# A change to a kernel

A Trainium2 kernel in raw Bass. Each change is traced through the code before it is run; then its result is given, and at the end why.

## The inputs

From the reference program:

~~~python
D_MODEL = 1024
BATCH = 1
SEQ = 512
DEPTH = 2
N_MIXERS = 2
N_GDN_LAYERS = (DEPTH + 1) // 2
N_DIFF_LAYERS = DEPTH // 2
GDN_HEADS = 8
GDN_DK = 128
GDN_DV = 128
GDN_QK = GDN_HEADS * GDN_DK
GDN_V = GDN_HEADS * GDN_DV
GDN_CONV = 4
GDN_CHUNK = 64
GDN_IN = 2 * GDN_QK + 2 * GDN_V + 2 * GDN_HEADS
DIFF_HEADS = 8
DIFF_HD = D_MODEL // (2 * DIFF_HEADS)
DIFF_IN = 3 * D_MODEL
DIFF_Q_BLOCK = 128
ROPE_THETA = 10000.0
FFN_HIDDEN = 2816
FFN_CONV = 3
DEEPNORM_ALPHA = (2.0 * DEPTH) ** 0.25
DEEPNORM_BETA = (8.0 * DEPTH) ** -0.25
LN_EPS = 1e-5
RMS_EPS = 1e-6
kernel_name = "hybrid_gdn_diffattn_convffn_deepnorm"
_drawn_inputs = setup_inputs
def setup_inputs(seed: int = 0) -> dict:
    key = jax.random.key(seed)
    ks = jax.random.split(key, 24)
    f32 = jnp.float32
    nrm = lambda k, shape, s: jax.random.normal(k, shape, f32) * s
    x = jax.random.normal(ks[0], (BATCH, SEQ, D_MODEL), f32)
    offset = jax.random.randint(ks[1], (BATCH, 1), 0, 4096, dtype=jnp.int32)
    positions = offset + jnp.arange(SEQ, dtype=jnp.int32)[None, :]
    ng, nd = N_GDN_LAYERS, N_DIFF_LAYERS
    conv_ch = 2 * GDN_QK + GDN_V
    dt = jnp.exp(jax.random.uniform(ks[2], (ng, GDN_HEADS), f32, math.log(1e-3), math.log(1e-1)))
    return {
        "x": x,
        "positions": positions,
        "gdn_w_in": nrm(ks[3], (ng, D_MODEL, GDN_IN), D_MODEL ** -0.5),
        "gdn_conv_w": nrm(ks[4], (ng, GDN_CONV, conv_ch), GDN_CONV ** -0.5),
        "gdn_a_log": jnp.log(jax.random.uniform(ks[5], (ng, GDN_HEADS), f32, 1.0, 16.0)),
        "gdn_dt_bias": dt + jnp.log(-jnp.expm1(-dt)),
        "gdn_norm_w": 1.0 + nrm(ks[6], (ng, GDN_DV), 0.02),
        "gdn_w_out": nrm(ks[7], (ng, GDN_V, D_MODEL), GDN_V ** -0.5 * DEEPNORM_BETA),
        "diff_w_in": nrm(ks[8], (nd, D_MODEL, DIFF_IN), D_MODEL ** -0.5),
        "diff_lam_q1": nrm(ks[9], (nd, DIFF_HD), 0.1),
        "diff_lam_k1": nrm(ks[10], (nd, DIFF_HD), 0.1),
        "diff_lam_q2": nrm(ks[11], (nd, DIFF_HD), 0.1),
        "diff_lam_k2": nrm(ks[12], (nd, DIFF_HD), 0.1),
        "diff_subln_w": 1.0 + nrm(ks[13], (nd, 2 * DIFF_HD), 0.02),
        "diff_w_out": nrm(ks[14], (nd, D_MODEL, D_MODEL), D_MODEL ** -0.5 * DEEPNORM_BETA),
        "ffn_w_up": nrm(ks[15], (DEPTH, D_MODEL, 2 * FFN_HIDDEN), D_MODEL ** -0.5),
        "ffn_conv_w": nrm(ks[16], (DEPTH, FFN_CONV, 2 * FFN_HIDDEN), FFN_CONV ** -0.5),
        "ffn_conv_b": nrm(ks[17], (DEPTH, 2 * FFN_HIDDEN), 0.01),
        "ffn_w_down": nrm(ks[18], (DEPTH, FFN_HIDDEN, D_MODEL), FFN_HIDDEN ** -0.5 * DEEPNORM_BETA),
        "ln_mix_g": 1.0 + nrm(ks[19], (DEPTH, D_MODEL), 0.02),
        "ln_mix_b": nrm(ks[20], (DEPTH, D_MODEL), 0.01),
        "ln_ffn_g": 1.0 + nrm(ks[21], (DEPTH, D_MODEL), 0.02),
        "ln_ffn_b": nrm(ks[22], (DEPTH, D_MODEL), 0.01),
    }
def setup_inputs(seed=0):
    import zlib
    import numpy as np
    out = dict(_drawn_inputs(seed))
    spreads = {}
    factors = {'gdn_norm_w': 24.165,
     'diff_lam_q1': 34.724,
     'diff_lam_k1': 50.096,
     'diff_lam_k2': 33.04,
     'diff_subln_w': 24.876,
     'ffn_conv_b': 8.0,
     'ln_mix_b': 3.1,
     'ln_ffn_b': 3.054,
     'diff_lam_q2': 8.0}
    for name, (base, spread) in spreads.items():
        noise = np.random.default_rng([zlib.crc32(name.encode()), seed]).standard_normal(out[name].shape)
        drawn = base * np.exp(spread * noise) if base else spread * noise
        out[name] = __import__('jax').numpy.asarray(drawn.astype(out[name].dtype))
    for name, factor in factors.items():
        out[name] = (out[name] * factor).astype(out[name].dtype)
    return out
~~~

## The kernel

This version passes the check below. Parts that the changes do not touch are left out, as marked.

~~~python
from contextlib import ExitStack
import itertools
import math
import numpy as np
import concourse.bass as bass
from concourse import mybir
F32 = mybir.dt.float32
F32R = mybir.dt.float32r
BF16 = mybir.dt.bfloat16
I32 = mybir.dt.int32
ALU = mybir.AluOpType
ACT = mybir.ActivationFunctionType
AX = mybir.AxisListType
ds = bass.ds
P = 128
T = 512
NT = T // P
D = 1024
KT = D // P
HEADS = 8
PAIRS = HEADS // 2
HD = 64
FFN = 2816
JT = FFN // P
DEPTH = 2
ALPHA = (2.0 * DEPTH) ** 0.25
LN_EPS = 1e-5
# ... lines 28 to 34 stand in the diff
WS = 4
# ... lines 36 to 42 stand in the diff
             [(0, 1), (2, 3), (4, 5), (6, 7)]]
TURN_BANKS = [OUT_BANKS[1], OUT_BANKS[0], OUT_BANKS[1], OUT_BANKS[2]]
UP_BANKS = [(0, 1, 2, 3), (0, 1, 4, 5)]
POOL_TB = 2
C_GDN_IN = 0
C_GDN_OUT = C_GDN_IN + 4 * HEADS
# ... lines 49 to 61 left out
def numbered(keys):
    return {k: i + 1 for i, k in enumerate(keys)}, len(keys)
LV = [f"{k}{s}" for s in LEVELS for k in ("P", "T", "TT") if (k, s) != ("T", LEVELS[-1])]
PE_AT, PE_N = numbered(["kk", "qk", "kt", "lt", "vt"] + LV
                       + ["v0", "w", "S0", "v1", "S1", "v2", "S2", "v3", "o", "ms"])
DVE_AT, DVE_N = numbered(["L", "T0a", "T0", "A", "Rw", "kd", "Rv"] + LV + ["S0", "S1", "S2", "o1", "og", "hi", "lo"])
# ... lines 68 to 83 left out
def build(nc, a):
    ctx = ExitStack()
    with ctx:
        def sb(name, shape, dt=F32):
            return ctx.enter_context(nc.sbuf_tensor(name, shape, dt))
        def sem(name):
            return ctx.enter_context(nc.semaphore(name))
# ... lines 91 to 98 left out
        u_hi = sb("u_hi", [P, JT, T], F32R)
        u_lo = sb("u_lo", [P, JT, T], F32R)
# ... lines 101 to 104 left out
        ident = sb("ident", [P, P])
        upto = sb("upto", [P, P])
        after = sb("after", [P, P])
# ... lines 108 to 110 left out
        mean_h = sb("mean_h", [P, P])
# ... lines 112 to 130 left out
        std = sb("std", [P, NT])
# ... lines 132 to 135 left out
        def place(region, slot, name, shape, dt=F32):
            return nc.alloc_sbuf_tensor_at(name, shape, dt, offset=free_at[region] + slot * slot_bytes)
# ... lines 138 to 142 left out
        from_mid = place("uh0", 5, "from_mid", [P, P])
        gcol_t = place("uh0", 7, "gcol_t", [P, P])
        ang, turns = place("y", 4, "ang", [P, T]), place("y", 5, "turns", [P, T])
        pos_i = place("y", 6, "pos_i", [P, T], I32)
        lamp = place("y", 7, "lamp", [P, 2, HD])
        acc_a = place("y", 0, "acc_a", [P, 2, T])
        acc_b = place("y", 2, "acc_b", [P, 2, T])
        qT, kT, vT, gT = ([place("y", 4 * e + i, f"{n}T{e}", [P, T]) for e in BOTH] for i, n in enumerate("qkvg"))
        sq_q = place("uh", 13, "sq_q", [P, T])
        sq_k = place("ul", 13, "sq_k", [P, T])
        sq_qk = [sq_q, sq_k]
        def pair(name, slot, shape=(P, NT, P)):
            return [place("uh", slot, f"{name}0", list(shape)), place("ul", slot, f"{name}1", list(shape))]
        PB, ROW, KD, ER, DT, DD, LT, TM, TT, RW, RV, QD = (pair(n, i) for i, n in enumerate(
            ["PB", "ROW", "KD", "ER", "DT", "DD", "LT", "TM", "TT", "RW", "RV", "QD"]))
        WN, AT, LM = ROW, DT, DD
        S_V = pair("SV", 12, (P, 2, P))
        v_tok = place("y", 0, "v_tok", [P, NT, D])
        qk_raw = [place("uh", i, f"qk_raw{i}", [P, T]) for i in range(2)]
        rope1 = [place("uh", 2 + i, f"rope1{i}", [P, T]) for i in range(2)]
        rope2 = [place("uh", 4 + i, f"rope2{i}", [P, T]) for i in range(2)]
        qr = place("uh", 6, "qr", [P, T])
        kr = place("uh", 8, "kr", [P, T])
        vh = place("uh", 9, "vh", [P, NT, P])
        Eb = [[place("ul", 2 * i + c, f"Eb{i}{c}", [P, T]) for c in range(2)] for i in range(2)]
# ... lines 168 to 174 stand in the diff
        gdn_lo = [place("uh", 4 * i + 2, f"gdn_lo{i}", [P, SLOT], F32R) for i in range(3)] + [
            place("y", 2, "gdn_lo3", [P, SLOT], F32R)]
        att_hi = [place("y", 0, "att_hi0", [P, SLOT], F32R), place("y", 4, "att_hi1", [P, SLOT], F32R),
                  place("uh", 0, "att_hi2", [P, SLOT], F32R), place("uh", 4, "att_hi3", [P, SLOT], F32R)]
        att_lo = [place("y", 2, "att_lo0", [P, SLOT], F32R), place("y", 6, "att_lo1", [P, SLOT], F32R),
                  place("uh", 2, "att_lo2", [P, SLOT], F32R), place("uh", 11, "att_lo3", [P, SLOT], F32R)]
        def chunk_at(c):
            for base, hi, lo in ((C_GDN_OUT, gdn_hi, gdn_lo), (C_ATT_OUT, att_hi, att_lo)):
                if base + WS <= c < base + HEADS:
                    return hi[c - base - WS], lo[c - base - WS]
            return w_hi[:, c % WS, :], w_lo[:, c % WS, :]
        bank = [ctx.enter_context(nc.psum_tensor(f"bank{i}", [P, T], F32)) for i in range(8)]
        def X(e, i):
            return bank[2 + 3 * e + i]
        raw_loaded = [sem(f"raw_loaded{i}") for i in range(RAW)]
        hi_ready, lo_ready, chunk_done = sem("hi_ready"), sem("lo_ready"), sem("chunk_done")
        bank_read = [sem("bank_read0"), sem("bank_read1")]
        x_loaded = [sem(f"x_loaded{i}") for i in range(NT)]
        params_loaded, rope_loaded, stored = sem("params_loaded"), sem("rope_loaded"), sem("stored")
        wab_loaded, wab_zero, gb_loaded = sem("wab_loaded"), sem("wab_zero"), sem("gb_loaded")
        rows_stored, row_loaded = sem("rows_stored"), sem("row_loaded")
        masks_ready, eps_ready = sem("masks_ready"), sem("eps_ready")
        turned = sem("turned")
        x_split = sem("x_split")
        x_hi_ready = sem("x_hi_ready")
        vec_turned, vec_ready = sem("vec_turned"), sem("vec_ready")
        ab_psum, ab_dve, ab_act = sem("ab_psum"), sem("ab_dve"), sem("ab_act")
        rope_dve, rope_act = sem("rope_dve"), sem("rope_act")
        lam_dve, lam_act = sem("lam_dve"), sem("lam_act")
        in_act, in_dve, in_sums = sem("in_act"), sem("in_dve"), sem("in_sums")
        d_pe, d_dve, d_act, d_pool = sem("d_pe"), sem("d_dve"), sem("d_act"), sem("d_pool")
        tb_done, ln_act, ln_dve, ln_pool = sem("tb_done"), sem("ln_act"), sem("ln_dve"), sem("ln_pool")
        f_act, f_dve = sem("f_act"), sem("f_dve")
        v_psum, v_out = sem("v_psum"), sem("v_out")
# ... lines 209 to 215 stand in the diff
            eng.wait_ge(bank_read[r % 2], half_t + 2)
        def wait_done(eng, stage, tb, half):
            kind, count = DONE[stage, tb, half]
            eng.wait_ge(tb_done if kind == "half" else chunk_done, count)
        def fcw(l, j, t):
            return vec[:, l, ds(j * 2 * JT + t, 1)] if j < 2 else vec[:, 2, ds(l * 2 * JT + t, 1)]
        def fcb(l, t):
            return vec[:, 3, ds(l * 2 * JT + t, 1)]
        def gcw(j, t):
            return vec[:, 4, ds(j * 24 + t, 1)]
# ... lines 226 to 228 left out
        att_w = small[:, 5:6]
        bias_rms = eps[:, 0:1]
        bias_ln = eps[:, 1:2]
        bias_rms_small = eps[:, 2:3]
# ... lines 233 to 235 left out
        def tile_of(w, col):
            return w[:, ds(col, P)].rearrange("(k p) n -> p k n", p=P)
        def split_hi(act, base, it, r):
# ... lines 239 to 242 left out
            nc.scalar.activation(w_hi[:, s, :], raw[:, (base + r) % RAW, :], ACT.Copy).then_inc(hi_ready, 1)
        def split_lo(dve, base, it, r):
            s = (base + r) % WS
            dve.wait_ge(hi_ready, base + WS * it + r + 1)
            nc.vector.tensor_tensor(w_lo[:, s, :], raw[:, (base + r) % RAW, :], w_hi[:, s, :].bitcast(F32),
                                    ALU.subtract).then_inc(lo_ready, 1)
        def hold_hi(act, c, free):
            act.wait_ge(raw_loaded[c % RAW], 16 * (c // RAW + 1))
            act.wait_ge(*free)
            nc.scalar.activation(chunk_at(c)[0][:, :], raw[:, c % RAW, :], ACT.Copy).then_inc(hi_ready, 1)
        def hold_lo(dve, c):
            dve.wait_ge(hi_ready, c + 1)
            hi, lo = chunk_at(c)
            nc.vector.tensor_tensor(lo[:, :], raw[:, c % RAW, :], hi[:, :].bitcast(F32),
                                    ALU.subtract).then_inc(lo_ready, 1)
# ... lines 258 to 373 left out
        def _(pool):
            m = [0]
            def made(ins):
                m[0] += 1
                ins.then_inc(masks_ready, 1)
# ... lines 379 to 421 left out
            with pool.Fori(0, PAIRS) as it:
                for e in BOTH:
# ... lines 424 to 428 left out
                    pool.wait_ge(in_dve, 1 + ID_N * h + ID["q norm"])
                    nc.gpsimd.tensor_tensor(QD[e][:, :, :], qT[e][:, :].rearrange("p (n t) -> p n t", n=NT),
                                            ER[e][:, :, :], ALU.mult).then_inc(d_pool, 1)
                    pool.wait_ge(d_dve, D_DVE0 + h * DVE_N + DVE_AT["A"])
                    nc.gpsimd.tensor_tensor(AT[e][:, :, :], AT[e][:, :, :], rep(upto[:, :]),
                                            ALU.mult).then_inc(d_pool, 1)
                    pool.wait_ge(d_act, from_act + ACT_AT["LT"])
                    nc.gpsimd.tensor_tensor(TT[e][:, :, :], LT[e][:, :, :], rep(level1T[:, :]),
                                            ALU.mult).then_inc(d_pool, 1)
# ... lines 438 to 470 left out
        def _(act):
            def hi(j, tb):
# ... lines 473 to 485 left out
            nc.scalar.activation(wab_hi[:, :, 0:2 * HEADS], w_ab[:, :, :], ACT.Copy).then_inc(wab_act, 1)
# ... lines 487 to 492 left out
            nc.scalar.activation(abT[0:2 * HEADS, :], bank[2][0:2 * HEADS, :], ACT.Copy).then_inc(abT_act, 1)
# ... lines 494 to 500 left out
            nc.scalar.activation(z, z, ACT.Exp, scale=-1.0).then_inc(ab_act, 1)
            nc.scalar.activation(ab[:, 1, :, HEADS:], b_in, ACT.Exp, scale=-1.0).then_inc(ab_act, 1)
            act.wait_ge(ab_act, 1)
            nc.scalar.activation(z, z, ACT.Ln, bias=ones[:, 0:1]).then_inc(ab_act, 1)
            nc.scalar.activation(heads_row[:, 0, :], heads_row[:, 0, :], ACT.Exp).then_inc(ab_act, 1)
            act.wait_ge(ab_dve, 5)
            nc.scalar.activation(b_in, ab[:, 1, :, HEADS:], ACT.Ln).then_inc(ab_act, 1)
            act.wait_ge(ab_psum, 6)
            nc.scalar.activation(bege[:, :, :], bank[2][:, 64:96].rearrange("p (n h) -> p n h", n=NT),
                                 ACT.Exp).then_inc(ab_act, 1)
            nc.scalar.activation(kdecs[:, :, :], bank[2][:, 96:128].rearrange("p (n h) -> p n h", n=NT),
                                 ACT.Exp).then_inc(ab_act, 1)
            act.wait_ge(lam_dve, 2)
            nc.scalar.activation(small[:, 2:4], small[:, 0:2], ACT.Exp).then_inc(lam_act, 1)
            def tap(h, r):
                act.wait_ge(chunk_done, 4 * h + r + 1)
                act.wait_ge(in_act, 1 + IA_N * h + (IA["q silu"] if r == 3 else 0))
                nc.scalar.activation(scr[:, r % 2, :], bank[r % 2][:, :], ACT.Copy,
                                     scale=gcw(3, (r - 1) * 8 + h)).then_inc(in_act, 1)
            def silu(h, e, r):
# ... lines 521 to 523 left out
                if r < 3:
                    act.wait_ge(in_act, 1 + IA_N * h + IA["qk"[r - 1] + " silu"])
                    nc.scalar.activation(sq_qk[r - 1][:, :], dst[:, :], ACT.Square).then_inc(in_act, 1)
            def norm_ln(h, e, i):
                act.wait_ge(in_sums, 2 * h + i + 1)
                nc.scalar.activation(sq_qk[i][:, :], X(e, i)[:, :], ACT.Ln, bias=bias_rms).then_inc(in_act, 1)
            def norm_exp(h, i):
                act.wait_ge(in_act, 1 + IA_N * h + IA["qk"[i] + " ln"])
                nc.scalar.activation(sq_qk[i][:, :], sq_qk[i][:, :], ACT.Exp, scale=-0.5).then_inc(in_act, 1)
            def step(h, e, more):
# ... lines 534 to 539 left out
                for dst, col, sign, key in ((DD, neg_col, 1.0, "DDr"), (DT, gcol, -1.0, "DTr")):
                    for n in range(NT):
                        ins = nc.scalar.activation(dst[e][:, n, :], ROW[e][:, n, :], ACT.Relu,
                                                   bias=col[:, n, ds(h, 1)], scale=sign)
                    ins.then_inc(d_act, 1)
                for dst, key in ((DD, "DDr"), (DT, "DTr")):
                    act.wait_ge(d_act, 1 + h * ACT_N + ACT_AT[key])
                    nc.scalar.activation(dst[e][:, :, :], dst[e][:, :, :], ACT.Exp, scale=-1.0).then_inc(d_act, 1)
                for n in range(NT):
                    ins = nc.scalar.activation(ER[e][:, n, :], ROW[e][:, n, :], ACT.Exp, bias=gmid[:, n, ds(h, 1)])
                ins.then_inc(d_act, 1)
                silu(h, e, 3)
                pe("lt")
                nc.scalar.activation(LT[e][:, :, :], v3(X(e, 0)), ACT.Copy).then_inc(d_act, 1)
# ... lines 554 to 566 left out
                nc.scalar.activation(S_V[e][:, 1, :], X(e, 1)[:, 0:P], ACT.Copy).then_inc(d_act, 1)
                pe("w")
                nc.scalar.activation(WN[e][:, :, :], v3(X(e, 0)), ACT.Copy, scale=-1.0).then_inc(d_act, 1)
                if more:
                    silu(h + 1, 1 - e, 2)
                for n in range(1, NT):
                    pe(f"v{n}")
                    nc.scalar.activation(S_V[e][:, 1, :], X(e, 1)[:, n * P:(n + 1) * P], ACT.Copy).then_inc(d_act, 1)
# ... lines 575 to 577 left out
                nc.scalar.activation(PB[e][:, :, :].rearrange("p n t -> p (n t)"), X(e, 2)[:, :],
                                     ACT.Square).then_inc(d_act, 1)
# ... lines 580 to 584 left out
                nc.scalar.activation(rms, X(e, 0)[:, :], ACT.Ln, bias=bias_rms).then_inc(d_act, 1)
# ... lines 586 to 589 left out
                nc.scalar.activation(rms, rms, ACT.Exp, scale=-0.5).then_inc(d_act, 1)
            split_hi(act, C_GDN_IN, 0, 3)
            act.wait_ge(ab_psum, 7)
            nc.scalar.activation(gcol_t[0:NT * HEADS, :], bank[2][0:NT * HEADS, 192:192 + P], ACT.Copy).then_inc(ab_act, 1)
# ... lines 594 to 610 left out
            def deviation(i, tb):
                act.wait_ge(ln_dve, LN_N * i + LN["mv", tb])
                nc.scalar.activation(std[:, tb:tb + 1], mv[:, tb, 1:2], ACT.Sqrt, bias=bias_ln).then_inc(ln_act, 1)
# ... lines 614 to 632 left out
            def split_up(l, r):
# ... lines 634 to 636 left out
                nc.scalar.activation(w_hi[:, c % WS, :], raw[:, c % RAW, :], ACT.Copy).then_inc(hi_ready, 1)
# ... lines 638 to 655 left out
            def ffn(l):
                def tiles(it):
                    for r in range(4):
# ... lines 659 to 666 left out
                        nc.scalar.activation(acc, b[:, :], ACT.Identity, bias=fcb(l, t),
                                             scale=fcw(l, 2, t)).then_inc(f_act, 1)
# ... lines 669 to 671 left out
                        else:
                            act.wait_ge(f_dve, 1 + 4 * p + 3)
                            nc.scalar.activation(u_hi[:, ds(2 * it + s, 1), :].rearrange("p a t -> p (a t)"), acc,
                                                 ACT.Copy).then_inc(f_act, 1)
# ... lines 676 to 683 left out
            for tb in range(NT):
                for half in range(2):
                    wait_done(act, ST_V, tb, half)
                    nc.scalar.activation(v_tok[:, tb, half * T:(half + 1) * T], bank[2 * tb + half][:, :],
                                         ACT.Copy).then_inc(v_out, 1)
            def take(g, kind):
                act.wait_ge(chunk_done, C_QK + 2 * g + kind + 1)
                if not (isinstance(g, int) and g == 0):
                    act.wait_ge(rope_pool, 2 * g + kind - 1)
                nc.scalar.activation(qk_raw[kind][:, :], bank[kind][:, :], ACT.Copy,
                                     scale=(HD ** -0.5 if kind == 0 else 1.0)).then_inc(bank_read[kind], 1)
            def step(it, r):
                h = 2 * it + r
                more = not (isinstance(h, int) and h == HEADS - 1)
                def exps(qb):
                    W = (qb + 1) * P
                    for c in range(2):
                        act.wait_ge(t_dve, 1 + h * TD_N + TD["max", qb, c])
                        nc.scalar.activation(Eb[qb % 2][c][:, 0:W], bank[4 + 2 * (qb % 2) + c][:, 0:W], ACT.Exp,
                                             bias=att_col[:, qb % 2, 0, c:c + 1],
                                             accum_out=att_col[:, qb % 2, 1, c:c + 1]).then_inc(t_act, 1)
                def turned_p(qb):
# ... lines 706 to 721 stand in the diff
                turned_p(0)
                if not more:
                    split_hi(act, C_QK, it, 2 * r + 5)
                exps(2)
                turned_p(1)
                if not more:
# ... lines 728 to 730 left out
                if more:
                    split_hi(act, C_QK, it, 2 * r + 4)
                    take(h + 1, 0)
                else:
                    hold_hi(act, C_ATT_OUT + 5, (v_head, HEADS))
                turned_p(3)
# ... lines 737 to 749 stand in the diff
            step(0, 0)
            with act.Fori(0, PAIRS - 1) as it:
# ... lines 752 to 757 stand in the diff
        @block.vector
        def _(dve):
            nc.vector.memset(eps[:, 0:1], RMS_EPS)
            nc.vector.memset(eps[:, 2:3], RMS_EPS * SMALL * SMALL)
            nc.vector.memset(small[:, :], 0.0)
# ... lines 763 to 767 left out
            def lo(j, tb):
                for half in range(2):
                    dve.wait_ge(x_hi_ready, stage_x(j, tb, half))
                    nc.vector.tensor_tensor(tokens(x_lo, tb, half), turned_bank(j, tb, half),
                                            tokens(x_hi, tb, half).bitcast(F32), ALU.subtract).then_inc(x_split, 1)
            lo(0, 0)
            lo(0, 1)
            split_lo(dve, 0, 0, 0)
            lo(0, 2)
            lo(0, 3)
            split_lo(dve, 0, 0, 1)
            dve.wait_ge(wab_act, 1)
            nc.vector.tensor_tensor(wab_lo[:, :, 0:2 * HEADS], w_ab[:, :, :], wab_hi[:, :, 0:2 * HEADS].bitcast(F32),
                                    ALU.subtract).then_inc(wab_dve, 1)
# ... lines 782 to 784 left out
            nc.vector.tensor_scalar(ang[:, :], ang[:, :], inv_f[:, 0:1], None, ALU.mult).then_inc(rope_dve, 1)
            def table(t, shift, k):
                dve.wait_ge(rope_dve, k)
                nc.vector.tensor_scalar(turns[:, :], ang[:, :], 1.0 / TWO_PI, shift, ALU.mult, ALU.add).then_inc(rope_dve, 1)
                dve.wait_ge(rope_dve, k + 1)
                nc.vector.tensor_scalar(turns[:, :], turns[:, :], ROUND, ROUND, ALU.add, ALU.subtract).then_inc(rope_dve, 1)
# ... lines 791 to 815 left out
            nc.vector.scalar_tensor_tensor(z, a_in, -1.0, a_in, ALU.mult, ALU.max).then_inc(ab_dve, 1)
# ... lines 817 to 821 left out
            nc.vector.reciprocal(beta[:, :, :], ab[:, 1, :, HEADS:]).then_inc(ab_dve, 1)
# ... lines 823 to 825 left out
            nc.vector.scalar_tensor_tensor(gdec[:, :, :], a_in, -1.0,
                                           heads_row[:, 0, :].unsqueeze(1).to_broadcast([P, NT, HEADS]),
                                           ALU.mult, ALU.mult).then_inc(ab_dve, 1)
# ... lines 829 to 832 left out
            nc.vector.tensor_tensor(neg_col[:, :, :], ab[:, 0, :, HEADS:], gcol[:, :, :], ALU.subtract).then_inc(ab_dve, 1)
            dve.wait_ge(ab_act, 7)
            nc.vector.tensor_tensor(bege[:, :, :], bege[:, :, :], beta[:, :, :], ALU.mult).then_inc(ab_dve, 1)
            for i in range(2):
                ins = nc.vector.tensor_tensor(lamp[:, i, :], lamv[:, 2 * i, :], lamv[:, 2 * i + 1, :], ALU.mult)
            ins.then_inc(lam_dve, 1)
# ... lines 839 to 841 left out
            nc.vector.tensor_tensor(small[:, 6:7], small[:, 3:4], small[:, 2:3], ALU.subtract).then_inc(lam_dve, 1)
# ... lines 843 to 845 left out
            nc.vector.tensor_scalar(att_w, att_nw, (1.0 - LAM_INIT) * SMALL, None, ALU.mult).then_inc(lam_dve, 1)
            def tap(h, r, j):
# ... lines 848 to 853 left out
                ins = nc.vector.scalar_tensor_tensor(acc[:, sh:T], bank[r % 2][:, 0:T - sh], gcw(3 - sh, i * 8 + h),
                                                     acc[:, sh:T], ALU.mult, ALU.add)
                ins.then_inc(in_dve if j < 2 else bank_read[r % 2], 1)
            def norms(h, e):
                for i, name in enumerate("qk"):
                    dve.wait_ge(in_act, 1 + IA_N * h + IA[name + " exp"])
                    x = (qT, kT)[i][e]
                    nc.vector.scalar_tensor_tensor(x[:, :], sq_qk[i][:, :], P ** -0.5 if i == 0 else 1.0, x[:, :],
                                                   ALU.mult, ALU.mult).then_inc(in_dve, 1)
            def step(h, e, more):
# ... lines 864 to 875 left out
                def masked(i):
                    pe(f"P{LEVELS[i]}")
                    nc.vector.tensor_tensor(PB[e][:, :, :], v3(X(e, 0)), rep(level[:, i + 1, :]),
                                            ALU.mult).then_inc(d_dve, 1)
# ... lines 880 to 890 left out
                nc.vector.tensor_tensor(LM[e][:, :, :], v3(X(e, 0)), DD[e][:, :, :], ALU.mult).then_inc(d_dve, 1)
                own("L")
                nc.vector.tensor_tensor(TM[e][:, :, :], LM[e][:, :, :], rep(level[:, 0, :]), ALU.mult).then_inc(d_dve, 1)
                own("T0a")
                nc.vector.tensor_tensor(TM[e][:, :, :], TM[e][:, :, :], rep(ident[:, :]), ALU.add).then_inc(d_dve, 1)
                pe("qk")
                act("DT")
                nc.vector.tensor_tensor(AT[e][:, :, :], v3(X(e, 1)), DT[e][:, :, :], ALU.mult).then_inc(d_dve, 1)
                pe("kt")
                nc.vector.tensor_tensor(RW[e][:, :, :], v3(X(e, 2)), bc(bege), ALU.mult).then_inc(d_dve, 1)
                nc.vector.tensor_tensor(KD[e][:, :, :], v3(X(e, 2)), bc(kdecs), ALU.mult).then_inc(d_dve, 1)
                pe("vt")
                nc.vector.tensor_tensor(RV[e][:, :, :], v3(X(e, 1)), bc(beta), ALU.mult).then_inc(d_dve, 1)
# ... lines 904 to 953 left out
                out, slot = TM[e][:, :, :].rearrange("p n t -> p (n t)"), ds(h, 1)
                u = u_hi[:, slot, :].rearrange("p a t -> p (a t)")
                dve.wait_ge(d_act, 1 + h * ACT_N + ACT_AT["rms"])
                nc.vector.tensor_tensor(TM[e][:, :, :], v3(X(e, 2)), LT[e][:, :, :], ALU.mult).then_inc(d_dve, 1)
                own("o1")
                nc.vector.scalar_tensor_tensor(out, out, gdn_nw, gT[e][:, :], ALU.mult, ALU.mult).then_inc(d_dve, 1)
# ... lines 960 to 962 left out
                nc.vector.tensor_tensor(u_lo[:, slot, :].rearrange("p a t -> p (a t)"), out, u.bitcast(F32),
                                        ALU.subtract).then_inc(d_dve, 1)
# ... lines 965 to 994 left out
            def scaled(i, tb):
                y, mean, rstd = x_tok[:, tb, :], mv[:, tb, 0:1], std[:, tb:tb + 1]
                if tb >= POOL_TB:
                    if tb == POOL_TB:
                        dve.wait_ge(gb_loaded, 32 * (i + 1))
                    nc.vector.scalar_tensor_tensor(y, y, mean, gb[:, 0, :], ALU.subtract, ALU.mult).then_inc(ln_dve, 1)
                dve.wait_ge(ln_act, NT * i + tb + 1)
                nc.vector.reciprocal(rstd, rstd).then_inc(ln_dve, 1)
                dve.wait_ge(ln_dve, LN_N * i + LN["inv", tb])
                if tb < POOL_TB:
                    nc.vector.tensor_scalar(y, y, mean, rstd, ALU.subtract, ALU.mult).then_inc(ln_dve, 1)
# ... lines 1006 to 1053 left out
            def ffn(l):
                def tiles(it):
                    for r in range(4):
# ... lines 1057 to 1065 left out
                        nc.vector.scalar_tensor_tensor(acc[:, 1:T], b[:, 0:T - 1], fcw(l, 1, t),
                                                       acc[:, 1:T], ALU.mult, ALU.add).then_inc(f_dve, 1)
# ... lines 1068 to 1071 left out
                        if not gate:
                            wait_read(dve, 1, T_UP[l] // 2 + 2 * it + s)
                            nc.vector.tensor_tensor(acc, acc_a[:, s, :], acc, ALU.mult).then_inc(f_dve, 1)
                            dve.wait_ge(f_act, 1 + 4 * p + 4)
                            slot = ds(2 * it + s, 1)
                            nc.vector.tensor_tensor(u_lo[:, slot, :].rearrange("p a t -> p (a t)"), acc,
                                                    u_hi[:, slot, :].rearrange("p a t -> p (a t)").bitcast(F32),
                                                    ALU.subtract).then_inc(f_dve, 1)
# ... lines 1080 to 1088 left out
            def rope(g, kind):
                name = "qk"[kind]
                last = R_DVE0 + RD_N * g
                dve.wait_ge(rot_pe, 2 * g + kind + 1)
                nc.vector.tensor_tensor(rope2[kind][:, :], bank[4 + kind][:, :], sin[:, :], ALU.mult).then_inc(rope_head, 1)
                dve.wait_ge(rope_head, last + RD["rope2 " + name])
                dve.wait_ge(rope_pool, 2 * g + kind + 1)
                dst = (qr, kr)[kind]
# ... lines 1097 to 1118 stand in the diff
                more = not (isinstance(h, int) and h == HEADS - 1)
                def own(*key):
                    dve.wait_ge(t_dve, 1 + h * TD_N + TD[key])
                def maxima(qb):
                    for c in range(2):
# ... lines 1124 to 1127 left out
                def mix(qb):
# ... lines 1129 to 1131 left out
                    nc.vector.reciprocal(col[:, 2, :], col[:, 1, :]).then_inc(t_dve, 1)
                    own("rec", qb)
                    nc.vector.tensor_scalar(e1, e1, col[:, 2, 1:2], neg_lam, ALU.mult, ALU.mult).then_inc(t_dve, 1)
                    own("e1", qb)
                    nc.vector.scalar_tensor_tensor(Pm[qb % 2][:, 0:W], e0, col[:, 2, 0:1], e1, ALU.mult,
                                                   ALU.add).then_inc(t_dve, 1)
                rope(h, 1)
# ... lines 1139 to 1146 stand in the diff
                mix(1)
# ... lines 1148 to 1155 stand in the diff
                    split_lo(dve, C_QK, it, 2 * r + 4)
                else:
                    hold_lo(dve, C_ATT_OUT + 4)
# ... lines 1159 to 1167 stand in the diff
                nc.vector.tensor_scalar(att_o[:, :], bank[3][:, :], ROOT_MAX, -ROOT_MAX, ALU.min,
                                        ALU.max).then_inc(n_dve, 1)
                if not more:
                    hold_lo(dve, C_ATT_OUT + 6)
            rope(0, 0)
            step(0, 0)
            with dve.Fori(0, PAIRS - 1) as it:
# ... lines 1175 to 1183 stand in the diff
            down(1)
        @block.tensor
        def _(pe):
            def turn(j, tb):
                for half in range(2):
                    for q in range(4):
                        k = 4 * half + q
                        ins = nc.tensor.transpose(bank[TURN_BANKS[j][tb][half]][:, q * P:(q + 1) * P],
                                                  x_tok[:, tb, k * P:(k + 1) * P], ident[:, :])
                    ins.then_inc(turned, 1)
# ... lines 1194 to 1203 left out
            def unit(i, tb, k, c, K, hi, lo, held, done):
                pe.wait_ge(lo_ready, c + 1)
                tok, (high, low) = slice(tb * P, (tb + 1) * P), chunk_at(c)
                for half in range(2):
# ... lines 1208 to 1210 left out
                    ins = nc.tensor.matmul(out, lo[:, k, tok], high[:, cols], start=False, stop=(k == K - 1))
                    if held and half == 1:
                        ins.then_inc(chunk_done, 1)
                    elif done:
                        ins.then_inc(tb_done, 1)
            def block_products(b, s, k, last, cols=slice(0, T)):
                hi, lo = (w[:, s, k * P:(k + 1) * P] for w in (w_hi, w_lo))
# ... lines 1218 to 1220 left out
                ins = nc.tensor.matmul(out, lo, x_hi[:, k, cols], start=False, stop=last)
                if last and cols.stop == T:
                    ins.then_inc(chunk_done, 1)
# ... lines 1224 to 1230 left out
            def square_sum(h, e, i):
                pe.wait_ge(in_act, 1 + IA_N * h + IA["qk"[i] + " sq"])
# ... lines 1233 to 1235 left out
            def step(h, e, more):
# ... lines 1237 to 1242 left out
                def fill(p0, p1):
                    if more:
                        project(h + 1, p0, p1)
                    else:
                        for q in range(p0 * 2 * GDN_AHEAD // (4 * KT), p1 * 2 * GDN_AHEAD // (4 * KT)):
                            if q == 0:
                                pe.wait_ge(bank_read[0], T_UP[0] // 2 + 1)
                                pe.wait_ge(bank_read[1], T_UP[0] // 2 + 1)
                            if q == 1:
                                pe.wait_ge(d_act, 1 + (HEADS - 1) * ACT_N)
                                pe.wait_ge(d_dve, D_DVE0 + (HEADS - 1) * DVE_N)
                            if q == 2 * GDN_AHEAD - 2:
                                pe.wait_ge(d_dve, D_DVE0 + h * DVE_N)
                            mixer_unit(0, q % 2, q // 2)
                def four(i, lhsT, rhs, turn=False):
                    for n in range(NT):
                        out = X(e, i)[:, n * P:(n + 1) * P]
                        if turn:
                            ins = nc.tensor.transpose(out, lhsT(n), ident[:, :])
                        else:
                            ins = nc.tensor.matmul(out, lhsT(n), rhs(n), start=True, stop=True)
                    ins.then_inc(d_pe, 1)
                def part(i, lhsT, rhs, s, h):
                    for n in range(NT):
                        c = slice(n * P, (n + 1) * P)
                        ins = nc.tensor.matmul(halves(X(e, i)[:, c], s, h), lhsT[e][:, n, :], halves(rhs[e][:, n, :], s, h),
                                               start=True, stop=True)
                    ins.then_inc(d_pe, 1)
# ... lines 1271 to 1276 left out
                pe.wait_ge(in_dve, 1 + ID_N * h + ID["k norm"])
# ... lines 1278 to 1313 left out
                S, V = S_V[e][:, 0, :], S_V[e][:, 1, :]
                for n in range(NT):
                    c = slice(n * P, (n + 1) * P)
                    ins = nc.tensor.matmul(X(e, 1)[:, c], TT[e][:, n, :], RV[e][:, n, :], start=True, stop=(n == 0))
                    if n > 0:
                        dve(f"S{n - 1}")
                        ins = nc.tensor.matmul(X(e, 1)[:, c], WN[e][:, n, :], S, start=False, stop=True)
                    ins.then_inc(d_pe, 1)
# ... lines 1322 to 1353 left out
            for k in range(KT):
                nc.tensor.matmul(bank[2][:, :], wab_hi[:, k, :], x_hi[:, k, :], start=(k == 0), stop=False)
                nc.tensor.matmul(bank[2][:, :], wab_hi[:, k, :], x_lo[:, k, :], start=False, stop=False)
                ins = nc.tensor.matmul(bank[2][:, :], wab_lo[:, k, :], x_hi[:, k, :], start=False, stop=(k == KT - 1))
            ins.then_inc(ab_psum, 1)
            pe.wait_ge(params_loaded, 16 * N_PARAMS)
            for i in range(5):
                nr = VEC_ROWS[i]
                nc.tensor.transpose(bank[3 + i][:, 0:nr], rows[0:nr, i, :], ident[0:nr, 0:nr]).then_inc(vec_turned, 1)
            pe.wait_ge(abT_act, 1)
            for i in range(NT):
                ins = nc.tensor.transpose(bank[2][:, 16 * i:16 * i + 16], abT[0:16, i * P:(i + 1) * P],
                                          ident[0:16, 0:16])
            ins.then_inc(ab_psum, 1)
# ... lines 1368 to 1377 left out
            nc.tensor.transpose(bank[2][0:NT * HEADS, 192:192 + P], gcol[:, :, :].rearrange("p n h -> p (n h)"),
                                ident[:, :]).then_inc(ab_psum, 1)
# ... lines 1380 to 1467 left out
                    if k == 0:
                        pe.wait_ge(lo_ready, C_QK + 2 * g + kind + 1)
                        pe.wait_ge(bank_read[kind], T_QK // 2 + g + 1)
                    block_products(kind, (C_QK + 2 * odd + kind) % WS, k, k == KT - 1)
            def rotate(g, kind):
# ... lines 1473 to 1481 stand in the diff
                def dve(*key):
                    pe.wait_ge(t_dve, 1 + h * TD_N + TD[key])
                def act(*key):
                    pe.wait_ge(t_act, 1 + h * TA_N + TA[key])
                def fill(p0, p1):
                    if last:
                        for q in range(len(ATT_FILL)):
                            if p0 <= ATT_FILL[q][0] < p1:
                                if q == 0:
                                    pe.wait_ge(bank_read[0], T_UP[1] // 2 + 1)
                                    pe.wait_ge(bank_read[1], T_UP[1] // 2 + 1)
                                if ATT_FILL[q][1:] == (1, 0):
                                    act("exp", 2, 1)
                                mixer_unit(1, *ATT_FILL[q][1:])
                    else:
                        project_qk(h + 1, (r + 1) % 2, p0, p1)
                def scores(qb):
# ... lines 1499 to 1501 left out
                    for c in range(2):
                        half = slice(P // 2 * c, P // 2 * (c + 1))
# ... lines 1504 to 1508 left out
                def turn(qb):
                    dve("Pm", qb)
                    if qb > 0:
                        act("PT", qb - 1)
                    for kb_ in range(qb + 1):
                        c = slice(kb_ * P, (kb_ + 1) * P)
                        ins = nc.tensor.transpose(bank[2][:, c], Pm[qb % 2][:, c], ident[:, :])
                    ins.then_inc(t_pe, 1)
# ... lines 1517 to 1539 stand in the diff
                scores(3)
                values(1)
                fill(8, 10)
                turn(2)
                fill(10, 11)
                values(2)
                fill(11, 13)
# ... lines 1547 to 1549 left out
                fill(13, 15)
                values(3)
                fill(15, 16)
                act("PT", NT - 1)
            pe.wait_ge(v_out, 2)
            project_qk(0, 0, 0, 2 * KT)
            pe.wait_ge(v_out, 2 * NT)
            rotate(0, 0)
            step(0, 0)
            with pe.Fori(0, PAIRS - 1) as it:
# ... lines 1560 to 1566 stand in the diff
            for k in (HEADS - 2, HEADS - 1):
                pe.wait_ge(n_dve, ND_N * (k + 1))
                for tb in range(3):
                    mixer_unit(1, tb, k)
            mixer_rest(1)
            ffn_start(1)
            ffn(1)
            down(1)
TA, TA_N = numbered([("exp", 0, 0), ("exp", 0, 1), ("exp", 1, 0), ("exp", 1, 1), ("PT", 0), ("exp", 2, 0), ("exp", 2, 1),
                     ("PT", 1), ("exp", 3, 0), ("exp", 3, 1), ("PT", 2), ("PT", 3)])
def mixed(qb):
    return [("rec", qb), ("e1", qb), ("Pm", qb)]
def highest(qb):
    return [("max", qb, c) for c in range(2)]
TD, TD_N = numbered([*highest(0), *highest(1), *mixed(0), *mixed(1), *highest(2), *highest(3), *mixed(2), *mixed(3)])
# ... lines 1582 to 1588 stand in the diff
N_PARAMS = DEPTH * 4 + 2 + 4 + 2 + 4
N_MASKS = 2 + 1 + 2 + 2 + 4 + 1 + 1 + 3 * 7 + 2 + 2 + 2 + 3
AB_DVE = 12
def finished():
    last = [C_GDN_OUT + HEADS - 1, C_DOWN[0] + JT - 1, C_V + KT - 1, C_ATT_OUT + HEADS - 1, C_DOWN[1] + JT - 1]
# ... lines 1594 to 1603 left out
LN, LN_N = numbered([(key, tb, *rest) for tb in range(NT) for key, *rest in
                     [("z", 0), ("z", 1), ("bn", 0), ("bn", 1), ("mv",)]
                     + ([("inv",), ("n",)] if tb < POOL_TB else [("c",), ("inv",), ("y", 0), ("y", 1)])])
LP, LP_N = numbered([(key, tb) for tb in range(POOL_TB) for key in ("g", "b")])
# ... lines 1608 to 1625 left out
~~~

## The check

Each version is built for the chip and then run in the instruction-level simulator with its race detector on. The run must end, and the outputs must be finite and agree with the reference within bounds. A version can fail by a data race, a semaphore race, a deadlock, NaN or inf, wrong values, a read of memory that it has not written, or a refusal by the build. The simulator fills memory that was never written with NaN and refuses most reads of bytes that still belong to an earlier tile.

## Change 1, to the kernel above

~~~diff
--- before.py
+++ after.py
@@ -28,7 +28,7 @@
 RMS_EPS = 1e-6
 F32_MAX = float(np.finfo(np.float32).max)
 ROOT_MAX = 1.8446e19
-SMALL = 2.0 ** -32
+SMALL = 2.0 ** -8
 LAM_INIT = 0.8 - 0.6 * math.exp(-0.3)
 SLOT = 1024
 RAW = 2
@@ -36,7 +36,7 @@
 LEVELS = [2, 4, 8, 16, 32, 64]
 GDN_AHEAD = HEADS - 1
 ATT_AHEAD = HEADS - 2
-ATT_FILL = [(1, 0, 0), (3, 0, 1), (6, 0, 2), (8, 0, 3), (10, 1, 0), (11, 1, 1), (12, 1, 2), (13, 1, 3), (14, 0, 4),
+ATT_FILL = [(1, 0, 0), (5, 0, 1), (6, 0, 2), (8, 0, 3), (10, 1, 0), (11, 1, 1), (12, 1, 2), (13, 1, 3), (14, 0, 4),
             (14, 1, 4), (15, 0, 5), (15, 1, 5)]
 HELD = WS
 OUT_BANKS = [[(0, 1), (2, 3), (4, 6), (5, 7)], [(0, 1), (2, 3), (4, 5), (6, 7)], [(0, 1), (4, 5), (6, 7), (2, 3)],
@@ -168,7 +168,7 @@
         Pm = [place("ul", 4 + i, f"Pm{i}", [P, T]) for i in range(2)]
         PTs = [place("ul", 6 + i, f"PTs{i}", [P, T]) for i in range(2)]
         att_sq = place("ul", 8, "att_sq", [P, T])
-        att_std = place("ul", 9, "att_std", [P, T])
+        att_rms = place("ul", 9, "att_rms", [P, 2, NT])
         att_o = place("ul", 10, "att_o", [P, T])
         att_col = place("ul", 11, "att_col", [P, 2, 3, 2])
         gdn_hi = [place("uh", 4 * i, f"gdn_hi{i}", [P, SLOT], F32R) for i in range(3)] + [place("y", 0, "gdn_hi3", [P, SLOT], F32R)]
@@ -209,7 +209,7 @@
         wab_act, wab_dve, abT_act = sem("wab_act"), sem("wab_dve"), sem("abT_act")
         t_pe, t_dve, t_act, v_head = sem("t_pe"), sem("t_dve"), sem("t_act"), sem("v_head")
         rot_pe, rope_pool, rope_head = sem("rot_pe"), sem("rope_pool"), sem("rope_head")
-        n_sq, n_sum, n_std, n_dve = sem("n_sq"), sem("n_sum"), sem("n_std"), sem("n_dve")
+        n_pe, n_act, n_dve = sem("n_pe"), sem("n_act"), sem("n_dve")
         def halves(x, s, h):
             return x.rearrange("p (b h j) -> p b h j", h=2, j=s)[:, :, h, :]
         def wait_read(eng, r, half_t):
@@ -706,16 +706,10 @@
                     W = (qb + 1) * P
                     act.wait_ge(t_pe, 1 + h * TP_N + TP["turn", qb])
                     nc.scalar.activation(PTs[qb % 2][:, 0:W], bank[2][:, 0:W], ACT.Copy).then_inc(t_act, 1)
-                def norm(g):
-                    act.wait_ge(n_sum, g + 1)
-                    nc.scalar.activation(att_std[:, :], bank[2][:, :], ACT.Ln, bias=bias_rms_small,
-                                         scale=SMALL * SMALL).then_inc(n_std, 1)
-                    act.wait_ge(n_std, 2 * g + 1)
-                    nc.scalar.activation(att_std[:, :], att_std[:, :], ACT.Exp, scale=-0.5).then_inc(n_std, 1)
-                if not (isinstance(h, int) and h == 0):
-                    norm(h - 1)
                 exps(0)
                 exps(1)
+                if not (isinstance(h, int) and h == 0):
+                    out_hi(h - 1)
                 split_hi(act, C_QK, it, 2 * r + 3)
                 if not more:
                     split_hi(act, C_QK, it, 2 * r + 4)
@@ -737,13 +731,21 @@
                 if not more:
                     hold_hi(act, C_ATT_OUT + 6, (rope_head, R_DVE0 + RD_N * h + RD["kr"]))
                     hold_hi(act, C_ATT_OUT + 7, (rope_head, R_DVE0 + RD_N * h + RD["kr"]))
-                act.wait_ge(n_dve, ND_N * h + ND["oc"])
-                nc.scalar.activation(att_sq[:, :], att_o[:, :], ACT.Square).then_inc(n_sq, 1)
                 if more:
                     take(h + 1, 1)
-                if not more:
-                    norm(h)
-            nc.scalar.preload_act_table_set("natural_log_exp_and_others")
+                act.wait_ge(n_dve, ND_N * h + ND["oc"])
+                for qb in range(NT):
+                    c = slice(qb * P, (qb + 1) * P)
+                    ins = nc.scalar.activation(att_sq[:, c], att_o[:, c], ACT.Square, scale=P ** -0.5,
+                                               accum_out=att_rms[:, 0, qb:qb + 1])
+                ins.then_inc(n_act, 1)
+                act.wait_ge(n_act, NA_N * h + NA["sq"])
+                nc.scalar.activation(att_rms[:, 1, :], att_rms[:, 0, :], ACT.Sqrt, bias=bias_rms_small,
+                                     scale=SMALL * SMALL).then_inc(n_act, 1)
+            def out_hi(h):
+                act.wait_ge(n_pe, h + 1)
+                nc.scalar.activation(u_hi[:, ds(h, 1), :].rearrange("p a t -> p (a t)"), bank[3][:, :], ACT.Copy,
+                                     scale=att_w).then_inc(n_act, 1)
             take(0, 0)
             split_hi(act, C_QK, 0, 2)
             take(0, 1)
@@ -752,6 +754,7 @@
                 for r in (1, 2):
                     step(it, r)
             step(0, HEADS - 1)
+            out_hi(HEADS - 1)
             mixer_out(1)
             ffn(1)
             down(1)
@@ -1097,22 +1100,23 @@
                 nc.vector.tensor_tensor(dst[:, :], rope1[kind][:, :], rope2[kind][:, :], ALU.add).then_inc(rope_head, 1)
             def n_own(h, name):
                 dve.wait_ge(n_dve, ND_N * h + ND[name])
-            def guarded(h):
-                dve.wait_ge(n_std, 2 * h + 2)
-                nc.vector.scalar_tensor_tensor(att_std[:, :], bank[2][:, :], F32_MAX / P, att_std[:, :], ALU.is_le,
-                                               ALU.mult).then_inc(n_dve, 1)
-            def weighted(h):
-                n_own(h, "rw")
-                nc.vector.scalar_tensor_tensor(att_o[:, :], att_o[:, :], att_w, att_std[:, :], ALU.mult,
-                                               ALU.mult).then_inc(n_dve, 1)
-            def split_out(h):
+            def normed(h):
+                ms, rstd = att_rms[:, 0, :], att_rms[:, 1, :]
+                dve.wait_ge(n_act, NA_N * h + NA["std"])
+                nc.vector.reciprocal(rstd, rstd).then_inc(n_dve, 1)
+                n_own(h, "inv")
+                nc.vector.scalar_tensor_tensor(rstd, ms, F32_MAX / P, rstd, ALU.is_le, ALU.mult).then_inc(n_dve, 1)
+                n_own(h, "flag")
+                for qb in range(NT):
+                    block_o = att_o[:, qb * P:(qb + 1) * P]
+                    ins = nc.vector.tensor_scalar(block_o, block_o, rstd[:, qb:qb + 1], None, ALU.mult)
+                ins.then_inc(n_dve, 1)
+            def out_lo(h):
                 slot = ds(h, 1)
-                u = u_hi[:, slot, :].rearrange("p a t -> p (a t)")
-                n_own(h, "o")
-                nc.vector.tensor_copy(u, att_o[:, :]).then_inc(n_dve, 1)
-                n_own(h, "hi")
-                nc.vector.tensor_tensor(u_lo[:, slot, :].rearrange("p a t -> p (a t)"), att_o[:, :], u.bitcast(F32),
-                                        ALU.subtract).then_inc(n_dve, 1)
+                dve.wait_ge(n_act, NA_N * h + NA["hi"])
+                nc.vector.scalar_tensor_tensor(u_lo[:, slot, :].rearrange("p a t -> p (a t)"), bank[3][:, :], att_w,
+                                               u_hi[:, slot, :].rearrange("p a t -> p (a t)").bitcast(F32),
+                                               ALU.mult, ALU.subtract).then_inc(n_dve, 1)
             def step(it, r):
                 h = 2 * it + r
                 first = isinstance(h, int) and h == 0
@@ -1139,8 +1143,10 @@
                 maxima(0)
                 maxima(1)
                 if not first:
-                    guarded(h - 1)
+                    normed(h - 1)
                 mix(0)
+                if not first:
+                    out_lo(h - 1)
                 split_lo(dve, C_QK, it, 2 * r + 3)
                 if not more:
                     split_lo(dve, C_QK, it, 2 * r + 4)
@@ -1148,8 +1154,6 @@
                 maxima(2)
                 if not more:
                     split_lo(dve, C_QK, it, 2 * r + 5)
-                if not first:
-                    weighted(h - 1)
                 maxima(3)
                 mix(2)
                 if more:
@@ -1159,9 +1163,6 @@
                 mix(3)
                 if not more:
                     hold_lo(dve, C_ATT_OUT + 5)
-                if not first:
-                    split_out(h - 1)
-                    n_own(h - 1, "lo")
                 if more:
                     rope(h + 1, 0)
                 dve.wait_ge(t_pe, 1 + h * TP_N + TP["pv"])
@@ -1175,9 +1176,8 @@
                 for r in (1, 2):
                     step(it, r)
             step(0, HEADS - 1)
-            guarded(HEADS - 1)
-            weighted(HEADS - 1)
-            split_out(HEADS - 1)
+            normed(HEADS - 1)
+            out_lo(HEADS - 1)
             hold_lo(dve, C_ATT_OUT + 7)
             mixer_out(1)
             ffn(1)
@@ -1473,9 +1473,12 @@
                 wait_read(pe, kind, T_QK // 2 + g)
                 nc.tensor.matmul(bank[4 + kind][:, :], swap[:, :], qk_raw[kind][:, :], start=True,
                                  stop=True).then_inc(rot_pe, 1)
-            def mean_square(h):
-                pe.wait_ge(n_sq, h + 1)
-                nc.tensor.matmul(bank[2][:, :], mean_h[:, :], att_sq[:, :], start=True, stop=True).then_inc(n_sum, 1)
+            def turned_out(h):
+                pe.wait_ge(n_dve, ND_N * h + ND["o"])
+                for qb in range(NT):
+                    c = slice(qb * P, (qb + 1) * P)
+                    ins = nc.tensor.transpose(bank[3][:, c], att_o[:, c], ident[:, :])
+                ins.then_inc(n_pe, 1)
             def step(it, r):
                 h = 2 * it + r
                 last = isinstance(h, int) and h == HEADS - 1
@@ -1517,23 +1520,26 @@
                 def values(qb):
                     act("PT", qb)
                     for kb_ in range(qb + 1):
-                        ins = nc.tensor.matmul(bank[3][:, qb * P:(qb + 1) * P], vh[:, kb_, :],
-                                               PTs[qb % 2][:, kb_ * P:(kb_ + 1) * P], start=(kb_ == 0),
-                                               stop=(kb_ == qb))
+                        ins = nc.tensor.matmul(bank[3][:, qb * P:(qb + 1) * P], PTs[qb % 2][:, kb_ * P:(kb_ + 1) * P],
+                                               vh[:, kb_, :], start=(kb_ == 0), stop=(kb_ == qb))
                     if qb == NT - 1:
                         ins.then_inc(t_pe, 1)
+                first = isinstance(h, int) and h == 0
                 fill(0, 1)
-                if not (isinstance(h, int) and h == 0):
-                    mean_square(h - 1)
                 rotate(h, 1)
                 fill(1, 3)
                 pe.wait_ge(rope_head, R_DVE0 + RD_N * h + RD["kr"])
                 scores(0)
                 scores(1)
-                fill(3, 6)
+                fill(3, 5)
+                if not first:
+                    turned_out(h - 1)
+                fill(5, 6)
                 turn(0)
                 scores(2)
                 pe.wait_ge(v_head, h + 1)
+                if not first:
+                    pe.wait_ge(n_dve, ND_N * (h - 1) + ND["lo"])
                 values(0)
                 fill(6, 8)
                 turn(1)
@@ -1560,7 +1566,7 @@
                 for r in (1, 2):
                     step(it, r)
             step(0, HEADS - 1)
-            mean_square(HEADS - 1)
+            turned_out(HEADS - 1)
             pe.wait_ge(t_act, 1 + (HEADS - 1) * TA_N + TA["exp", 3, 1])
             for k in range(ATT_AHEAD):
                 mixer_unit(1, 2, k)
@@ -1582,7 +1588,8 @@
 TP, TP_N = numbered([("sc", 0, 0), ("sc", 0, 1), ("sc", 1, 0), ("sc", 1, 1), ("turn", 0), ("sc", 2, 0), ("sc", 2, 1),
                      ("turn", 1), ("sc", 3, 0), ("sc", 3, 1), ("turn", 2), ("turn", 3), "pv"])
 RD, RD_N = numbered(["rope2 q", "qr", "rope2 k", "kr"])
-ND, ND_N = numbered(["oc", "rw", "o", "hi", "lo"])
+ND, ND_N = numbered(["oc", "inv", "flag", "o", "lo"])
+NA, NA_N = numbered(["sq", "std", "hi"])
 D_DVE0 = 1 + DVE_N
 R_DVE0 = 1 + RD_N
 VEC_ROWS = [90, 88, 88, 88, 96]
~~~

### Trace

1. Hunks in order:
   - `SMALL` goes from 2^-32 to 2^-8.
   - `ATT_FILL` unit (0,1) moves from position 3 to 5.
   - `att_std` [P,T] becomes `att_rms` [P,2,NT] in the same slot, ul 9.
   - Semaphores `n_sq/n_sum/n_std` become `n_pe/n_act`.
   - ACT: `norm` and the table preload go. Squares with `accum_out`, a Sqrt and `out_hi` (bank 3 to `u_hi`) come in, and `take(h+1,1)` moves ahead of the `oc` wait.
   - DVE: `guarded/weighted/split_out` become `normed/out_lo`, and a trailing wait on `lo` goes.
   - PE: `mean_square` (bank 2) becomes `turned_out` (bank 3), the `values` operands swap, and there is a new wait on `lo`.
   - `ND` keys are renamed (still 5), and `NA` has 3 keys.

2. Layout. `values` now has `PTs[...]` (k by q) stationary and `vh[:, kb_, :]` (k by d) moving. TensorE computes lhsT.T @ rhs, so block qb of bank 3 is [q, d], 128 columns. `oc` clips it into `att_o`. Squares run over `att_o[:, c]`, which is d for fixed q, with `scale=P ** -0.5`, so column qb holds the mean square. `turned_out` transposes each block to [d, q], making bank 3 [d, T], which is the old layout of `u_hi`. `att_w` is per partition, now d, as it was when `att_o` was d-major. Orientation agrees throughout.

3. Scale. Sqrt gives SMALL·sqrt(ms+eps), since `eps[:, 2:3]` is RMS_EPS·SMALL². Its reciprocal carries 1/SMALL, and `att_w` carries SMALL. They cancel, as both are built from the constant. Extremes: a clip at 1.8446e19 squared over 128 is 2.66e36, and 128 of them sum to about 3.4026e38, below F32_MAX. The Sqrt input is at most about 2^112 and the reciprocal at least about 2^-56, all finite. The flag compares ms with `F32_MAX / P`, the same quantity (a mean) as before. A false flag gives zero times a finite number. Normalised values reach about 256·11.3 before `att_w`. No overflow arises here.

4. Counting `n_act`. Step h ends with sq (3h+1) and std (3h+2); `out_hi(h)` in step h+1 adds hi (3h+3). ACT program order is sq0, std0, hi0, sq1 and so on, with `out_hi(HEADS-1)` after the last step, so the total is 24. `normed(7)` waits 23 and `out_lo(7)` waits 24. Middle trip h=3: waits 10, 11, 12. `n_dve`: oc(h) at the end of step h, then inv, flag, o, lo in step h+1, so 5h+1 to 5h+5. PE's tail waits are `ND_N * (k + 1)` = 35 and 40, each a lo. Each semaphore has one incrementing engine, so no wait can be met by another's increment.

5. Bank 3 between engines. PE's pv, then DVE `oc` (reads bank 3), then `o`, then `turned_out` (writes bank 3 after waiting `ND["o"]`), then `out_hi` on `n_pe` h+1, then `out_lo` on `NA["hi"]`. PE then waits `ND_N * (h - 1) + ND["lo"]` before `values(0)`. ACT and DVE reads are serial, so there is no collision either. At the tail, `OUT_BANKS[2]` gives tb 3 banks (2,3). Could `mixer_rest(1)` overwrite bank 3 early? The k=7 wait for 40 precedes it. Units tb 0 to 2 use 0,1,4,5,6,7.

6. `att_o` and `att_rms`. `normed` scales `att_o` in place after std, and ACT's squares precede std. The next `oc` waits pv, which PE issues after `turned_out`; matmuls complete in program order, so the read is over. With the old `n_own(h - 1, "lo")` gone, `out_lo` no longer reads `att_o`, and the count reaches PE before `values(0)`. The squares of h+1 rewrite `att_rms[:,0]` only after oc(h+1), later than flag and o of h on the same chain. Within DVE, `n_own` on inv and flag separates each dependent pair. The Sqrt waits on `NA["sq"]`. The three squares without an increment sit in ACT's strict FIFO ahead of the one that counts. `att_sq` is written and read by nobody.

7. Deadlock on a middle trip. PE: scores 0 and 1, then `turned_out(h-1)`, which needs DVE maxima(0), maxima(1), then `normed`, which needs std(h-1) from ACT's previous step. ACT: exps 0 and 1, then `out_hi`. DVE: `mix(0)` needs exps(0), then `out_lo` needs hi. PE: `turn(0)` needs Pm 0, then the lo wait. Nothing there points backwards. `split_hi(2r+3)` now sits behind `out_hi`; its chunk 2h+3 is q/k kind 1 of h+1, first needed at fill(8,10), well after `turned_out`.

8. Last trip, h=7: chunk 2·7+3=17 is the second output chunk, needed by unit (0,1). At position 3 PE would have waited for it before `turned_out(6)`, while DVE's `split_lo` sits behind `out_lo(6)`, which needs `turned_out(6)`. Is that cycle present? The entry is now (5, 0, 1), so the unit runs in `fill(5, 6)`, after `turned_out`. Chunk 16 for (0,0) was split in step 6 as 2r+4. Ranges 0-1, 1-3, 3-5, 5-6, 6-8 on to 15-16 still hit each entry once. That cycle is open.

9. Tail: ACT's squares wait for oc(7), then `out_hi(7)`. DVE does `hold_lo` 6, `normed(7)`, `out_lo(7)`, `hold_lo` 7. `hold_hi` 6 and 7 precede ACT's `oc` wait and depend on kr of head 7 and raw loads; raw slot reuse for chunk 7 depends on `hold_lo` 5, ahead of oc. PE's `turned_out(7)` needs only DVE. It terminates.

10. Waits lost with removed blocks. `n_sq` on PE guarded only `att_sq`; bank 2 is closed for the next `turn(0)` by `act("PT", NT - 1)`. `n_sum` on ACT: Eb and `att_col` reuse is behind the max counts of head h, which DVE issues after the previous mixes. `n_std` on DVE: Pm reuse is behind pv. `take(h+1,1)` keeps its own `chunk_done` and `rope_pool` waits, and follows `turned_p(3)`, hence PE's `rotate(h,1)`.

11. u reads. Head 7's fills use k up to 5. PE waited for lo(5) at h=6 (30) before `values(0)`, so heads 0 to 5 are written, hi included because lo follows hi. `u_hi` slots are free of FFN reads by PE order through `n_pe`.

12. Legality. `out_lo` has one PSUM input. Copy with a [P,1] scale and `accum_out` already appear in this kernel. fp32 transposes go to fp32 PSUM. Without the preload, Sqrt and Exp alternate sets; the Trainium skill states that a compiler back-end pass puts a load before each activation that needs one, so this costs time rather than values. Uses of the removed names in omitted lines cannot be seen.

13. No fault was found. The riskiest new access is the transpose back into bank 3, closed by the waits on `ND["o"]` and `ND["lo"]`; next is the last-head cycle, closed by the moved `ATT_FILL` entry. The forecast is a pass.

Verdict before the run: it passes the check (chance of passing: 86 in 100).

### Result

The version passed the check.

## Why change 1 passed

A near version deadlocked:

~~~text
DeadlockException: Deadlock detected!
simulate(): machine quiescent with 56 timeline(s) still parked — deadlock:
  core 0 I-2074: parked on SemWait { wait: SyncWait { sync_type: semaphore, id: 158, ant_name: Some("n_pe"), wait_mode: sem_ge_imm, wait_value: Some(7), wait_reg: None }, receive_overhead_ns: 8 }
  core 0 I-4074: parked on SemWait { wait: SyncWait { sync_type: semaphore, id: 159, ant_name: Some("n_act"), wait_mode: sem_ge_imm, wait_value: Some(21), wait_reg: None }, receive_overhead_ns: 7 }
[cut]
~~~

From that version to this one:

~~~diff
--- before.py
+++ after.py
@@ -37,5 +37,5 @@
 GDN_AHEAD = HEADS - 1
 ATT_AHEAD = HEADS - 2
-ATT_FILL = [(1, 0, 0), (3, 0, 1), (6, 0, 2), (8, 0, 3), (10, 1, 0), (11, 1, 1), (12, 1, 2), (13, 1, 3), (14, 0, 4),
+ATT_FILL = [(1, 0, 0), (5, 0, 1), (6, 0, 2), (8, 0, 3), (10, 1, 0), (11, 1, 1), (12, 1, 2), (13, 1, 3), (14, 0, 4),
             (14, 1, 4), (15, 0, 5), (15, 1, 5)]
 HELD = WS
~~~

The change could most easily have broken in the last head, h = 7. There `turned_out(6)` follows `fill(3, 5)` on PE, and later work on ACT and DVE needs its result. ACT runs `out_hi(h - 1)` before `split_hi(act, C_QK, it, 2 * r + 3)`. DVE runs `out_lo(h - 1)` before the matching `split_lo`. With r = 7 that is chunk `C_QK` + 17, the second output chunk (`C_ATT_OUT` + 1), which unit (0, 1) awaits through `pe.wait_ge(lo_ready, c + 1)`.

The near version places that unit at position 3, inside `fill(3, 5)` and so ahead of `turned_out(6)`. The message shows `n_pe` awaited at 7, which is `out_hi(6)`, and `n_act` awaited at 21 = 3·6 + 3, which is `out_lo(6)`. PE's own parked wait falls in the cut part. It is likely the `lo_ready` wait of unit (0, 1), since the differing entry is the only changed line. The loop is then PE to DVE's split, to `out_lo`, to ACT's `out_hi`, back to PE.

The entry `(5, 0, 1)` moves the unit into `fill(5, 6)`, after `turned_out`, so each wait points to earlier work. The rule comes from the code: an in-order engine must not await a product that another engine makes only after consuming this engine's later instruction. The pass is a simulator result; the kernel on a chip is not run.

The trace in hindsight. The forecast was right. Step 8 decided it: it derives chunk 17, the order of `split_lo` behind `out_lo(6)`, and the moved entry that breaks the loop, and the near version's parked counts 7 and 21 match that order and step 4's count. Step 5's use of `OUT_BANKS[2]` for the tail and step 9's raw slot reuse rest partly on lines left out, and step 12 leaves the removed names in omitted lines open. The pass settles, for the simulator, that the build accepts the version and that bank 3 reuse raises no race. It does not time the activation table switches. Step 13 put the bank 3 transpose first and the cycle second; the near run shows the cycle was the live risk. No second fault was named.

To carry over. When a change makes one engine wait for a later result of another before preparing operands, check the special last trip: each filler unit must sit after the instruction that its operand's preparation now depends on.
